# A change to a kernel

A Trainium2 kernel in raw Bass. Each change is traced through the code before it is run; then its result is given, and at the end why.

## The inputs

From the reference program:

~~~python
D_MODEL = 1024
BATCH = 1
SEQ = 512
DEPTH = 2
N_A_LAYERS = DEPTH // 2
N_B_LAYERS = DEPTH - N_A_LAYERS
N_HEADS = 8
A_HEAD_DIM = 64
A_QK_WIDTH = N_HEADS * 2 * A_HEAD_DIM
A_V_WIDTH = N_HEADS * 2 * A_HEAD_DIM
B_GROUPS = ((128, 1), (512, 4), (2048, 16))
B_NUM_GROUPS = len(B_GROUPS)
B_HEAD_DIM = 64
B_QK_WIDTH = B_NUM_GROUPS * N_HEADS * B_HEAD_DIM
B_OUT_WIDTH = N_HEADS * B_HEAD_DIM
Q_BLOCK = 128
REL_BUCKETS = 32
REL_MAX_EXACT = 16
REL_MAX_DIST = 2048
MOE_GROUPS = 4
MOE_EXPERTS_PER_GROUP = 8
MOE_EXPERTS = MOE_GROUPS * MOE_EXPERTS_PER_GROUP
MOE_TOP_K = 2
MOE_HIDDEN = 512
MOE_BLOCK = 128
EPS = 1e-6
kernel_name = 'hybrid_yoco_diffattn_dilated_hmoe'
_drawn_inputs = setup_inputs
def setup_inputs(seed: int = 0) -> dict:
    key = jax.random.key(seed)
    ks = jax.random.split(key, 28)
    D = D_MODEL
    def nrm(k, shape, scale):
        return jax.random.normal(k, shape, jnp.float32) * scale
    def gain(k, shape):
        return 1.0 + 0.02 * jax.random.normal(k, shape, jnp.float32)
    return {
        'x': nrm(ks[0], (BATCH, SEQ, D), 1.0),
        'c': nrm(ks[1], (BATCH, D), 1.0),
        'rel_bias': nrm(ks[2], (REL_BUCKETS, N_HEADS), 0.5),
        'ada_w': nrm(ks[3], (DEPTH, D, 6 * D), 0.02),
        'ada_b': nrm(ks[4], (DEPTH, 6 * D), 0.02),
        'norm_attn': gain(ks[5], (DEPTH, D)),
        'norm_ffn': gain(ks[6], (DEPTH, D)),
        'a_w_qkv': nrm(ks[7], (N_A_LAYERS, D, 2 * A_QK_WIDTH + A_V_WIDTH), D ** -0.5),
        'a_q_norm': gain(ks[8], (N_A_LAYERS, A_HEAD_DIM)),
        'a_k_norm': gain(ks[9], (N_A_LAYERS, A_HEAD_DIM)),
        'a_lambda': nrm(ks[10], (N_A_LAYERS, 4, A_HEAD_DIM), 0.1),
        'a_subln': gain(ks[11], (N_A_LAYERS, 2 * A_HEAD_DIM)),
        'a_w_o': nrm(ks[12], (N_A_LAYERS, A_V_WIDTH, D), A_V_WIDTH ** -0.5),
        'kv_norm': gain(ks[13], (D,)),
        'kv_ada_w': nrm(ks[14], (D, 2 * D), 0.02),
        'kv_ada_b': nrm(ks[15], (2 * D,), 0.02),
        'kv_w': nrm(ks[16], (D, 2 * B_QK_WIDTH), D ** -0.5),
        'kv_k_norm': gain(ks[17], (B_NUM_GROUPS, B_HEAD_DIM)),
        'b_w_q': nrm(ks[18], (N_B_LAYERS, D, B_QK_WIDTH), D ** -0.5),
        'b_q_norm': gain(ks[19], (N_B_LAYERS, B_NUM_GROUPS, B_HEAD_DIM)),
        'b_w_o': nrm(ks[20], (N_B_LAYERS, B_OUT_WIDTH, D), B_OUT_WIDTH ** -0.5),
        'moe_w_group': nrm(ks[21], (DEPTH, D, MOE_GROUPS), D ** -0.5),
        'moe_b_group': nrm(ks[22], (DEPTH, MOE_GROUPS), 0.01),
        'moe_w_expert': nrm(ks[23], (DEPTH, D, MOE_EXPERTS), D ** -0.5),
        'moe_b_expert': nrm(ks[24], (DEPTH, MOE_EXPERTS), 0.01),
        'moe_w_gate': nrm(ks[25], (DEPTH, MOE_EXPERTS, D, MOE_HIDDEN), D ** -0.5),
        'moe_w_up': nrm(ks[26], (DEPTH, MOE_EXPERTS, D, MOE_HIDDEN), D ** -0.5),
        'moe_w_down': nrm(ks[27], (DEPTH, MOE_EXPERTS, MOE_HIDDEN, D), MOE_HIDDEN ** -0.5),
    }
def setup_inputs(seed=0):
    import zlib
    import numpy as np
    out = dict(_drawn_inputs(seed))
    spreads = {}
    factors = {'norm_attn': 7.802,
     'a_q_norm': 8.0,
     'a_k_norm': 6.35,
     'a_subln': 3.907,
     'kv_norm': 8.0,
     'kv_ada_b': 6.49,
     'kv_k_norm': 8.0,
     'b_q_norm': 8.0,
     'moe_b_group': 3.868,
     'moe_b_expert': 5.536}
    for name, (base, spread) in spreads.items():
        noise = np.random.default_rng([zlib.crc32(name.encode()), seed]).standard_normal(out[name].shape)
        drawn = base * np.exp(spread * noise) if base else spread * noise
        out[name] = jnp.asarray(drawn.astype(out[name].dtype))
    for name, factor in factors.items():
        out[name] = (out[name] * factor).astype(out[name].dtype)
    return out
~~~

## The kernel

This version passes the check below. Parts that the changes do not touch are left out, as marked.

~~~python
import math
from contextlib import ExitStack
import numpy as np
import concourse.bass as bass
from concourse import mybir
F32 = mybir.dt.float32
I32 = mybir.dt.int32
ALU = mybir.AluOpType
ACT = mybir.ActivationFunctionType
AX = mybir.AxisListType
ds = bass.ds
P = 128
D = 1024
S = 512
LAYERS = 2
KC = D // P
TC = S // P
# ... lines 18 to 21 left out
NG, PER_G, E, HID = 4, 8, 32, 512
NR = NG + E
# ... lines 24 to 30 left out
FALL = FDIST + 2 * P
C_ID, C_TRI, C_ONE = 0, 128, 256
C_IE, C_IG, C_AID, C_IOTA = 384, 416, 420, 428
# ... lines 34 to 42 stand in the diff
WIDE = 10
NB = WIDE + (E - WIDE) // 2
COLS = [0, 1] + [c for i in range(FIXED, WIDE) for c in (i, WIDE + i - FIXED)] + list(range(2 * WIDE - FIXED, NB))
# ... lines 46 to 86 left out
    out, at = [], 0
# ... lines 88 to 147 left out
        self.eng, self.sem, self.base, self.n, self.it, self.per = eng, sem, 0, 0, 0, 0
# ... lines 149 to 159 left out
        self.sem, self.base = sem, base
    def __call__(self, value):
        return self.sem, value + self.base
def program(nc, t, const, masks, buckets, out):
    with ExitStack() as ctx:
        def sb(name, shape, dt=F32):
            return ctx.enter_context(nc.sbuf_tensor(name, shape, dt))
        def sem(name):
            return ctx.enter_context(nc.semaphore(name))
        def dram(name, shape, dt=F32):
            return nc.dram_tensor(name, shape, dt, kind="Internal").ap()
        ring = sb("ring", [P, RING, KC * HALF])
        X = sb("X", [P, TC * D])
        XN = sb("XN", [P, TC * D])
        HT = sb("HT", [P, KC * S])
        T = sb("T", [P, H * S])
        V = sb("V", [P, TC * GROUPS * HALF])
        W = sb("W", [P, 3840])
# ... lines 178 to 183 stand in the diff
        lamw = sb("lamw", [P, 8])
        nlam = sb("nlam", [P, 1])
        rw = sb("rw", [P, KC * NR])
        rbias = sb("rbias", [P, NR])
        small = sb("small", [P, 48])
        small2 = sb("small2", [P, 40])
        gates = sb("gates", [P, 2, TC])
        tokc, dstc = sb("tokc", [P, 2], I32), sb("dstc", [P, 2], I32)
        pause = sb("pause", [P, 1])
        flag = sb("flag", [P, 1], I32)
        tok = sb("tok", [P, NB], I32)
        dst = sb("dst", [P, NB], I32)
        eid = sb("eid", [P, E], I32)
        psum = ctx.enter_context(nc.psum_tensor("psum", [P, 8 * 512], F32))
        bank = [psum[:, 512 * i:512 * (i + 1)] for i in range(8)]
# ... lines 199 to 201 left out
        x3 = X[:, :].rearrange("p (c n) -> p c n", c=TC)
        xn3 = XN[:, :].rearrange("p (c n) -> p c n", c=TC)
        ht3 = HT[:, :].rearrange("p (k s) -> p k s", k=KC)
        rw3 = rw[:, :].rearrange("p (k n) -> p k n", k=KC)
        vw = [D, GROUPS * HALF]
        val = [V[:, 0:TC * w].rearrange("p (c n) -> p c n", c=TC) for w in vw]
        T3 = T[:, :].rearrange("p (h s) -> p h s", h=H)
        mods, kvm = (modall[:, 0:48], modall[:, 64:112]), modall[:, 48:64]
        fb_d = dram("bias_scratch", [H, FALL])
        xn_d = [dram(f"xn_scratch{l}", [S, D]) for l in range(LAYERS)]
        ys_d = [dram(f"expert_rows{l}", [2 * S, D]) for l in range(LAYERS)]
        w_in = [sem(f"w_in{i}") for i in range(RING)]
# ... lines 214 to 220 stand in the diff
        out_done = sem("out_done")
        counts = dict(
            ss_ready=TC, rms_arg=TC, rms_root=TC, xn_ready=TC, xt_pe=KC, ht_ready=KC,
            proj_pe=UNITS0, proj_free=UNITS0, sq_ready=16, ms_pe=16, q_root=16, qk_pe=0, qk_t=0,
            s_pe=STEPS0, logits=STEPS0, exps=STEPS0, probs=STEPS0, pt_pe=STEPS0, pt=STEPS0,
# ... lines 226 to 232 stand in the diff
        turns = dict(gath=[16 * ((NB + 1) // 2), 16 * (NB // 2)], scat=[16 * ((NB + 1) // 2), 16 * (NB // 2)])
        sems = {n: sem(n) for n in counts}
        sems2 = {n: [sem(f"{n}{i}") for i in range(2)] for n in turns}
# ... lines 236 to 241 left out
        RS = W[:, 3072:3072 + S]
# ... lines 243 to 245 left out
        OU = XN[:, :].rearrange("p (k t n) -> p k t n", k=2, t=4)
# ... lines 247 to 249 left out
        ACC = [W[:, 2560 + HALF * i:2560 + HALF * (i + 1)] for i in range(2)]
# ... lines 251 to 255 left out
        HALF_ACC = [W[:, 2048 + 256 * i:2304 + 256 * i] for i in range(4)]
# ... lines 257 to 272 left out
        sm = [dict(**{n: Signal(sems[n], l * k) for n, k in counts.items()},
                              **{n: [Signal(x, l * k[i]) for i, x in enumerate(sems2[n])] for n, k in turns.items()})
              for l in range(LAYERS)]
# ... lines 276 to 278 left out
        ov = [dict(**{n: Signal(sem(f"ov_{n}_{l}"), int(n in ov_from_one)) for n in ov_names})
              for l in range(LAYERS)]
# ... lines 281 to 283 left out
        def half_slot(i):
            return ring[:, 5, 2048 * (i % 2):2048 * (i % 2 + 1)].rearrange("p (k n) -> p k n", k=KC)
        def slot3(n, k=KC):
# ... lines 287 to 295 stand in the diff
        block = ctx.enter_context(nc.Block())
        @block.sync
        def _(sp):
            def used(n):
                kind, l, i = ORDER[n]
                s = sm[l]
                if kind == "mod" and i < 4:
                    sp.wait_ge(mod_pe, i + 1)
                elif kind == "mod":
                    sp.wait_ge(mod_sum, i - 3)
                elif kind == "half":
                    sp.wait_ge(half_sum, i + 1)
                elif kind == "wo":
                    sp.wait_ge(*s["wo_pe"](TC * (i + 1) if l == 0 else 2 * TC))
                elif kind == "v" and l == 0:
                    sp.wait_ge(*s["proj_pe"](UNIT_AT["v", i, 3] + 1))
                elif kind == "v":
                    sp.wait_ge(*s["proj_pe"](TC * (i + 1)))
                elif kind == "kq" and l == 0:
                    sp.wait_ge(*s["proj_pe"](UNIT_AT["q", 2 * i + 1] + 1))
                elif kind == "kq":
                    sp.wait_ge(*s["qk_pe"](6 * (2 * (i // GROUPS) + 1) + 2 * (i % GROUPS) + 2))
                elif MOE_ORDER[i][1] == "d":
                    sp.wait_ge(*s["dn_pe"](2 * MOE_ORDER[i][0] + 2))
                else:
                    sp.wait_ge(*s["gu_pe"](2 * MOE_ORDER[i][0] + 1 + (MOE_ORDER[i][1] == "u")))
# ... lines 322 to 324 left out
            def load(n, src, k=KC):
                slot_free(n)
                sp.dma_start(slot3(n, k), src).then_inc(w_in[SLOT[n]], 16)
            def columns(w, b):
                return w[:, b * HALF:(b + 1) * HALF].rearrange("(k p) n -> p k n", p=P)
            for l in range(LAYERS):
                for n, (kind, layer, i) in enumerate(ORDER):
# ... lines 332 to 336 left out
                    elif kind == "half":
# ... lines 338 to 342 left out
                        sp.dma_start(half_slot(i), t["ada_w"][1][:, at:at + 256].rearrange("(k p) n -> p k n", p=P)).then_inc(half_in[i % 2], 16)
# ... lines 344 to 361 left out
                for i, (p, kind, half) in enumerate(MOE_ORDER):
# ... lines 363 to 365 left out
                    elif kind == "g":
                        if r == FIXED:
                            sp.wait_ge(*sm[l]["eid_ready"](1))
                        expert[r] = sp.value_load(eid[0:1, r:r + 1], min_val=0, max_val=E - 1)
                    g, u, d = expert_weights(l, expert[r])
                    if l == 1 and i == 2:
                        sp.wait_ge(*sm[1]["qk_pe"](N_TILES))
                    elif l == 1 and i == 3:
                        sp.wait_ge(*sm[1]["s_pe"](N_STEPS))
                    elif l == 1 and i == 4:
                        sp.wait_ge(*sm[1]["pt_pe"](N_STEPS))
                    if kind == "d":
# ... lines 378 to 384 stand in the diff
                    sp.wait_ge(*sm[l]["dn_pe"](2 * NB))
                    for b in range(OV_ROUNDS):
                        with sp.Fori(0, E) as e:
# ... lines 388 to 395 stand in the diff
                sp.wait_ge(*sm[1]["x_new"](c + 1))
                sp.dma_start(out[0, c * P:(c + 1) * P, :], x3[:, c, :]).then_inc(out_done, 16)
            sp.wait_ge(out_done, 16 * TC)
        @block.gpsimd
        def _(pool):
            step = Steps(pool, pool_s)
            pool.dma_start(x3, t["x"][0].rearrange("(c p) n -> p c n", p=P)).then_inc(x_in, 16)
            for o in ov:
# ... lines 404 to 410 left out
            for l in range(LAYERS):
                s, o = sm[l], ov[l]
                def gate_diag(to, cols):
                    pool.tensor_tensor(to, ident.unsqueeze(1).broadcast_to([P, KC, P]),
                                       cols.unsqueeze(2).broadcast_to([P, KC, P]), ALU.mult).then_inc(s["diag"].sem, 1)
                if l == 0:
                    pool.wait_ge(*s["s_pe"](STEPS0))
                    pool.dma_start(x3, t["x"][0].rearrange("(c p) n -> p c n", p=P)).then_inc(s["x_re_in"].sem, 16)
                    pool.wait_ge(mod_col, N_MOD0)
                    pool.wait_ge(*s["logits"](STEPS0))
                    pool.wait_ge(*s["proj_free"](UNITS0))
# ... lines 422 to 429 stand in the diff
                pool.dma_start(xn_d[l].rearrange("(c p) n -> p c n", p=P), xn3).then_inc(s["xn_out"].sem, 16)
                pool.wait_ge(*s["y_added"](2 * TC))
                pool.memset(V[:, 0:2 * D], 0.0).then_inc(s["g_zero"].sem, 1)
                pool.wait_ge(*s["xn_out"](16))
                pool.wait_ge(*s["route_pe"](1))
# ... lines 435 to 442 left out
                def gather(rows, b, signal):
                    pool.indirect_dma_start(V[:, b * D:(b + 1) * D], None, xn_d[l],
# ... lines 445 to 466 left out
                with pool.If(most > 0):
                    main_step, step = step, Steps(pool, o["step"].sem)
                    pool.wait_ge(*o["tok"](OV_ROUNDS))
                    for b in range(OV_ROUNDS):
                        with pool.Fori(0, E) as e:
# ... lines 472 to 478 left out
                            step(pool.tensor_copy(dstc[:, 0:1], dst_ov[:, ds(e + b * E, 1)]))
# ... lines 480 to 485 left out
                for c in range(TC):
                    if c >= 3:
                        pool.wait_ge(*s["comb_free"](c - 2))
                    at = V[:, (c % 3) * 2 * D:(c % 3 + 1) * 2 * D].rearrange("p (k n) -> p k n", k=2)
                    pool.dma_start(at, ys_d[l].rearrange("(k c p) n -> c p k n", k=2, p=P)[c]).then_inc(rows_in[c], 16)
        @block.scalar
        def _(act):
# ... lines 493 to 499 stand in the diff
            for at, src in vecs:
                act.dma_start(W[at:at + src.shape[0], 0:P], src).then_inc(vec_in, 16)
            for at, src in ((V_QG, t["a_q_norm"]), (V_KG, t["a_k_norm"])):
                for i in range(2):
                    act.dma_start(W[at:at + 1, i * DH:(i + 1) * DH], src).then_inc(vec_in, 16)
            for at, src in ((V_BQ, t["b_q_norm"][0]), (V_BK, t["kv_k_norm"])):
                for i in range(2):
# ... lines 507 to 512 stand in the diff
            act.wait_ge(setup_dve, 1)
            act.activation(cact[:, :], colV[:, V_C:V_C + KC], ACT.Silu).then_inc(setup_act, 1)
            act.wait_ge(setup_dve, 3)
            act.activation(lamw[:, 2:4], lamw[:, 0:2], ACT.Exp).then_inc(setup_act, 1)
            for l in range(LAYERS):
                s, o = sm[l], ov[l]
                mod, scl = mods[l], scls[:, l]
                def root(arg, done, c):
                    act.wait_ge(*arg(c + 1))
                    act.activation(small[:, 8 + c:9 + c], small[:, 4 + c:5 + c], ACT.Sqrt).then_inc(done.sem, 1)
                for c in range(TC):
                    if l == 0 and c == 0:
                        act.wait_ge(x_in, 16)
# ... lines 526 to 530 left out
                    act.activation(junk, x3[:, c, :], ACT.Square, accum_out=small[:, c:c + 1]).then_inc(s["ss_ready"].sem, 1)
# ... lines 532 to 534 left out
                if l == 0:
# ... lines 536 to 540 left out
                    act.wait_ge(mod_ready, 1)
                    for k in range(KC):
                        act.wait_ge(*s["xt_pe"](k + 1))
                        act.activation(ht3[:, k, :], bank[2 + k % 4], ACT.Identity,
                                       bias=mod[:, k:k + 1], scale=scl[:, 0, k:k + 1]).then_inc(s["ht_ready"].sem, 1)
# ... lines 546 to 558 left out
                    def step_exps(x):
                        p, b = probs0(x), 4 * (x % 2)
                        act.wait_ge(*s["logits"](x + 1))
                        for j, (h, c, at, n) in enumerate(segments(x)):
                            for i in range(2):
                                total = S0[:, c, h:h + 1] if i == 0 else small2[:, b // 2 + j:b // 2 + j + 1]
                                ins = act.activation(p[:, i, at:at + n], p[:, i, at:at + n], ACT.Exp, scale=-1.0,
                                                     bias=small[:, 16 + b + 2 * j + i:17 + b + 2 * j + i], accum_out=total)
# ... lines 567 to 579 left out
                    def sub_root(p):
                        act.wait_ge(*s["sub_arg"](p + 1))
                        step(act.activation(small[:, 32:40], small[:, 24:32], ACT.Ln))
                        act.activation(small[:, 32:40], small[:, 32:40], ACT.Exp, scale=-0.5).then_inc(s["sub_root"].sem, 1)
                    def head_out(h):
                        act.wait_ge(*s["ot_pe"](h + 1))
                        act.activation(OT0[h], bank[(2, 2, 2, 2, 2, 2, 5, 7)[h]], ACT.Identity,
                                       scale=colV[:, V_SUB:V_SUB + 1]).then_inc(s["ot_ready"].sem, 1)
# ... lines 588 to 621 left out
                else:
                    act.add_instruction(mybir.InstLoadActFuncSet(name=nc.get_next_instruction_name(), act_func_set_id=LN_EXP_SET))
                    for k in range(KC):
                        act.wait_ge(*s["xt_pe"](k + 1))
                        act.activation(ht3[:, k, :], bank[4 + k % 4], ACT.Identity, bias=kvm[:, k:k + 1],
                                       scale=scl[:, 2, k:k + 1]).then_inc(s["ht_ready"].sem, 1)
# ... lines 628 to 659 left out
                    def step_out(x):
                        hp, i = divmod(x, 4)
                        act.wait_ge(*s["o_pe"](x + 1))
                        to = OU[:, i // 2, hp, :]
# ... lines 664 to 686 left out
                for c in range(TC):
                    act.wait_ge(*s["y_added"](TC + c + 1))
                    if c:
                        act.wait_ge(*s["ss2"](c))
                    act.activation(W[:, 1024:1024 + D], x3[:, c, :], ACT.Square,
                                   accum_out=small[:, c:c + 1]).then_inc(s["ss2"].sem, 1)
# ... lines 693 to 695 left out
                for k in range(KC):
# ... lines 697 to 699 left out
                    act.activation(ht3[:, k, :], bank[4 + k % 4][:, :], ACT.Identity,
                                   bias=mod[:, 24 + k:25 + k], scale=scl[:, 1, k:k + 1]).then_inc(s["ht2"].sem, 1)
                act.wait_ge(*s["route_e"](1))
                act.activation(small2[:, 20:36], small2[:, 20:36], ACT.Exp).then_inc(s["route_e_done"].sem, 1)
                act.wait_ge(*s["route_e"](2))
                act.activation(small2[:, 36:40], small2[:, 36:40], ACT.Exp).then_inc(s["route_e_done"].sem, 1)
# ... lines 706 to 713 left out
                def rows_t(e, b):
                    for r in range(2):
# ... lines 716 to 718 left out
                        for q in range(4):
                            k = 4 * r + q
                            ins = act.activation(V[:, 2 * D + b * D + k * P:2 * D + b * D + (k + 1) * P],
                                                 bank[0][:, q * P:(q + 1) * P], ACT.Identity,
                                                 bias=mod[:, 24 + k:25 + k], scale=scl[:, 1, k:k + 1])
# ... lines 724 to 730 left out
                def y_half(e, b):
# ... lines 732 to 734 left out
                    act.activation(HT[:, b * D:b * D + HALF], bank[6][:, :], ACT.Identity).then_inc(s["y_evac"].sem, 1)
# ... lines 736 to 746 left out
                with act.If(most > 0):
                    for bb in range(OV_ROUNDS):
                        with act.Fori(0, E) as e:
                            u0 = bb * E
                            for r in range(2):
                                act.wait_ge(*o["xr_pe"](e * 2 + (2 * u0 + r + 1)))
                                for q in range(4):
                                    k = 4 * r + q
                                    ins = act.activation(V[:, 2 * D + k * P:2 * D + (k + 1) * P],
                                                         bank[0][:, q * P:(q + 1) * P], ACT.Identity,
                                                         bias=mod[:, 24 + k:25 + k], scale=scl[:, 1, k:k + 1])
                                ins.then_inc(o["xr_t"].sem, 1)
                            act.wait_ge(*o["gu_pe"](e * 2 + (2 * u0 + 1)))
                            act.activation(V[:, 4 * D:4 * D + HALF], bank[2][:, :], ACT.Silu).then_inc(o["silu"].sem, 1)
# ... lines 761 to 763 left out
        def _(dve):
            step = Steps(dve, dve_s)
            dve.wait_ge(setup_pe, 1)
            dve.tensor_copy(colV[:, :], bank[0][:, 0:V_END]).then_inc(setup_dve, 1)
# ... lines 768 to 772 left out
            dve.tensor_copy(colA[:, :], bank[1][:, 0:96]).then_inc(setup_dve, 1)
# ... lines 774 to 784 left out
            dve.wait_ge(bias_in, 32)
# ... lines 786 to 789 left out
            for l in range(LAYERS):
                s, o = sm[l], ov[l]
                mod, scl = mods[l], scls[:, l]
# ... lines 793 to 810 stand in the diff
                        if k == 0:
                            ins = dve.tensor_scalar(acc, w[:, 0, :], cact[:, 0:1], None, ALU.mult)
                        else:
                            ins = dve.scalar_tensor_tensor(acc, w[:, k, :], cact[:, k:k + 1], acc, ALU.mult, ALU.add)
                        if k < KC - 1:
                            step(ins)
                    if ks[-1] == KC - 1:
                        ins.then_inc(signal, 1)
                def half_columns(u):
# ... lines 820 to 829 stand in the diff
                def top_of(to, scores, table, to_max):
                    return dve.tensor_tensor_reduce(to, scores, table, -1.0, -NEG, ALU.add, ALU.min, to_max)
                if l == 0:
                    norm(s["ss_ready"], s["rms_arg"], s["rms_root"], s["xn_ready"])
# ... lines 834 to 840 stand in the diff
                            dve.wait_ge(*s["proj_pe"](n + 1))
                            if n == UNIT_AT["v", 0, 0]:
                                dve.wait_ge(setup_pe, 11)
                            dve.tensor_copy(val[0][:, c, HALF * g:HALF * (g + 1)], bank[n % 2]).then_inc(s["proj_free"].sem, 1)
                        else:
# ... lines 846 to 849 left out
                            gain = V_QG if kind == "q" else V_KG
                            dve.scalar_tensor_tensor(tile0(h, kind == "q"), bank[n % 2], colV[:, gain:gain + 1], RS0,
                                                     ALU.mult, ALU.mult).then_inc(s["proj_free"].sem, 1)
                    def step_mix(x):
# ... lines 854 to 856 left out
                        for j, (h, c, at, n) in enumerate(segs):
# ... lines 858 to 884 left out
                    def sub_norm(p):
                        dve.wait_ge(*s["sub_root"](p + 1))
                        v4 = xn3[:, :, 2 * P * p:2 * P * (p + 1)].rearrange("p c (h n) -> p c h n", h=2)
                        arg, y, u = small[:, 24:32], small[:, 32:40], small2[:, 24:32]
# ... lines 889 to 899 left out
                    for n in range(UNITS0 + 6):
# ... lines 901 to 914 left out
                            sub_norm(SUB_AT[n])
                        if n < TAIL and n in STEP_AT:
# ... lines 917 to 925 stand in the diff
                        dve.wait_ge(*s["ht_ready"](k + 1))
                        dve.tensor_scalar(HTQ[:, k, :], bank[4 + k % 4], scl[:, 0, k:k + 1], mod[:, k:k + 1], ALU.mult, ALU.add).then_inc(q_ht, 1)
                    for u in range(GROUPS * TC):
# ... lines 929 to 931 left out
                        for i in HALVES_AT[u]:
# ... lines 933 to 935 left out
                            mod_sum_of(HALF_ACC[i % 4], half_slot(i), range(KC), half_sum)
                        if u >= 2:
                            half_columns(u - 2)
# ... lines 939 to 945 stand in the diff
                        dve.wait_ge(*s["q_root"](n + 1))
                        if n >= 12:
                            dve.wait_ge(*s["s_pe"](4 * (n // 6 - 1)))
                        to, a, b = kq_tile(n), bank[n % 2], RS
                        if g:
                            to, a, b = by_residue(to), a.rearrange("p (n r) -> p n r", r=4), b.rearrange("p (n r) -> p n r", r=4)
                        dve.scalar_tensor_tensor(to, a, colV[:, gain:gain + 1], b, ALU.mult, ALU.mult).then_inc(s["qk_t"].sem, 1)
# ... lines 953 to 1010 left out
                for u in range(2 * TC):
                    hf, c = divmod(u, TC)
                    cols = slice(hf * HALF, (hf + 1) * HALF)
                    dve.wait_ge(*s["wo_pe"](u + 1))
# ... lines 1015 to 1023 stand in the diff
                EQ = W[:, 144:272].rearrange("p (c n) -> p c n", c=TC)
                EQG = W[:, 144:160].rearrange("p (c n) -> p c n", c=TC)
# ... lines 1026 to 1038 left out
                gmax, gidx, m1, i1, m2, i2 = (small2[:, 0:4], small2[:, 4:8], small2[:, 8:12], small2[:, 12:16],
                                              small2[:, 16:20], small[:, 0:4])
# ... lines 1041 to 1057 left out
                dve.tensor_tensor(eg, gl, over(gmax, NG), ALU.subtract).then_inc(s["route_e"].sem, 1)
# ... lines 1059 to 1070 left out
                dve.tensor_tensor(M3, OH[0], OH[1], ALU.add).then_inc(s["picked"].sem, 1)
                dve.tensor_tensor(e21, m2, m1, ALU.subtract).then_inc(s["route_e"].sem, 1)
                dve.wait_ge(*s["route_e_done"](1))
                step(dve.tensor_reduce(gsum, eg, AX.X, ALU.add))
                step(dve.reciprocal(gw, gsum))
                dve.wait_ge(*s["route_e_done"](2))
# ... lines 1077 to 1084 left out
                dve.wait_ge(*s["rank_pe"](1))
# ... lines 1086 to 1112 left out
                dve.tensor_reduce(pen[:, 0:1], BIG[:, 0, :], AX.X, ALU.max).then_inc(s["ranks_read"].sem, 1)
# ... lines 1114 to 1121 left out
                dve.wait_ge(*s["ranks_read"](1))
# ... lines 1123 to 1140 left out
                def hidden_t(e, b):
# ... lines 1142 to 1144 left out
                    dve.tensor_copy(V[:, 5 * D + b * HALF:5 * D + (b + 1) * HALF], bank[1][:, :]).then_inc(s["hid_t"].sem, 1)
                def y_half(e, b):
# ... lines 1147 to 1150 left out
                    dve.tensor_copy(HT[:, b * D + HALF:(b + 1) * D], bank[7][:, :]).then_inc(s["y_evac"].sem, 1)
# ... lines 1152 to 1158 left out
                with dve.If(most > 0):
# ... lines 1160 to 1178 left out
                    for bb in range(OV_ROUNDS):
                        with dve.Fori(0, E) as e:
# ... lines 1181 to 1186 left out
                            dve.tensor_copy(V[:, 5 * D:5 * D + HALF], bank[1][:, :]).then_inc(o["hid_t"].sem, 1)
                            dve.wait_ge(*o["y"](e * 2 + (2 * u0 + 1)))
                            dve.tensor_copy(HT[:, HALF:D], bank[7][:, :]).then_inc(o["y"].sem, 1)
                dve.wait_ge(*s["gate_row"](4))
                for c in range(TC):
# ... lines 1192 to 1197 left out
                    dve.tensor_tensor(x3[:, c, :], x3[:, c, :], r0, ALU.add).then_inc(s["x_new"].sem, 1)
# ... lines 1199 to 1206 left out
                if l == 0:
                    mean_square(n1["ss_ready"], n1["rms_arg"], TC - 1)
                    for c in range(TC - 2, TC):
                        normalised(n1["rms_root"], n1["xn_ready"], c)
        @block.tensor
        def _(pe):
            pe.wait_ge(const_in, 16)
            pe.wait_ge(vec_in, 16 * N_VEC)
            pe.transpose(bank[0][:, 0:V_END], W[0:V_END, 0:P], ident[0:V_END, 0:V_END]).then_inc(setup_pe, 1)
# ... lines 1216 to 1220 left out
            def mod_reduce(i):
                acc = ACC[i % 2]
                if i < 4:
                    pe.wait_ge(mod_part, i + 1)
                else:
# ... lines 1226 to 1232 stand in the diff
                n = AT["mod", 0, i]
                arrived(pe, n)
                if i >= 2:
                    pe.wait_ge(mod_part, i - 1)
                for r in range(2):
                    for q in range(4):
                        k = 4 * r + q
                        ins = pe.matmul(bank[4 + i % 2][32 * q:32 * (q + 1), :], W[:, 2048 + 32 * k:2048 + 32 * (k + 1)],
                                        slot3(n)[:, k, :], start=(r == 0), stop=(r == 1))
# ... lines 1242 to 1245 left out
            for l in range(LAYERS):
                s, o = sm[l], ov[l]
# ... lines 1248 to 1390 left out
                else:
                    pe.wait_ge(*s["xn_ready"](TC))
                    for k in range(KC):
# ... lines 1394 to 1396 left out
                        for c in range(TC):
                            ins = pe.transpose(bank[4 + k % 4][:, c * P:(c + 1) * P], xn3[:, c, k * P:(k + 1) * P], ident)
                        ins.then_inc(s["xt_pe"].sem, 1)
                    def half_reduce(u):
                        if u == 0:
                            pe.wait_ge(q_ht, KC)
                        if u >= 1:
                            pe.wait_ge(half_col, u)
                        for i in HALVES_AT[u]:
# ... lines 1406 to 1412 stand in the diff
                        g, c = divmod(u, TC)
                        n = AT["v", 1, g]
                        if c == 0:
# ... lines 1416 to 1418 left out
                        for k in range(KC):
# ... lines 1420 to 1424 left out
                            ins = pe.matmul(bank[u % 4], rows, slot3(n)[:, k, :], start=(k == 0), stop=(k == KC - 1))
# ... lines 1426 to 1543 left out
                    w3 = slot3(AT["wo", 1, 0], 4)
# ... lines 1545 to 1552 left out
                pe.wait_ge(*s["xn2"](TC))
                for k in range(KC):
                    if k >= 4:
                        pe.wait_ge(*s["ht2"](k - 3))
                    for c in range(TC):
# ... lines 1558 to 1564 stand in the diff
                        ins = pe.matmul(bank[0][:, c * NR:(c + 1) * NR], ht3[:, k, c * P:(c + 1) * P],
                                        rw3[:, k, :], start=(k == 0), stop=(k == KC - 1))
                ins.then_inc(s["route_pe"].sem, 1)
                pe.wait_ge(*s["picked"](1))
# ... lines 1569 to 1576 left out
                ins.then_inc(s["rank_pe"].sem, 1)
# ... lines 1578 to 1594 left out
                pe.wait_ge(*s["ranks_read"](1))
# ... lines 1596 to 1667 left out
                with pe.If(most > 0):
# ... lines 1669 to 1679 left out
                    for bb in range(OV_ROUNDS):
                        with pe.Fori(0, E) as e:
# ... lines 1682 to 1691 left out
                            for i in range(2):
                                for k in range(KC):
                                    ins = pe.matmul(bank[2 + 2 * i][:, :], V[:, 2 * D + k * P:2 * D + (k + 1) * P],
                                                    slot3(i)[:, k, :], start=(k == 0), stop=(k == KC - 1))
                                ins.then_inc(o["gu_pe"].sem, 1)
                            pe.wait_ge(*o["hid"](e + (u0 + 1)))
                            for k in range(4):
                                ins = pe.transpose(bank[1][:, k * P:(k + 1) * P],
                                                   V[:, 4 * D + k * P:4 * D + (k + 1) * P], ident)
                            ins.then_inc(o["hid_pe"].sem, 1)
                            pe.wait_ge(*o["hid_t"](e + (u0 + 1)))
                            for hf in range(2):
                                for k in range(4):
                                    ins = pe.matmul(bank[6 + hf][:, :], V[:, 5 * D + k * P:5 * D + (k + 1) * P],
                                                    slot3(2, 4)[:, k, hf * HALF:(hf + 1) * HALF],
# ... lines 1707 to 1713 stand in the diff
        'b_w_q', 'b_q_norm', 'b_w_o', 'moe_w_group', 'moe_b_group', 'moe_w_expert', 'moe_b_expert',
        'moe_w_gate', 'moe_w_up', 'moe_w_down']
def kernel(**inputs):
# ... lines 1717 to 1727 left out
    out = nc.dram_tensor("out_0_dram", (1, S, D), F32, kind="ExternalOutput").ap()
# ... lines 1729 to 1731 left out
~~~

## The check

Each version is built for the chip and then run in the instruction-level simulator with its race detector on. The run must end, and the outputs must be finite and agree with the reference within bounds. A version can fail by a data race, a semaphore race, a deadlock, NaN or inf, wrong values, a read of memory that it has not written, or a refusal by the build. The simulator fills memory that was never written with NaN and refuses most reads of bytes that still belong to an earlier tile. The race detector takes semaphore waits and drains, with what follows from them, as order. Queue order serves between TensorE's matmuls and transposes, except in the row-tile case below; on another engine it does not order a compute instruction's write after an earlier compute instruction's read, whatever the distance. It also counts as data races, when nothing orders them, two engines on one PSUM bank and 32-partition quadrant, reads included; two matmuls from different row tiles of one tiling mode into one bank and quadrant; and two Pool instructions in which different Q7 cores both read or both write the same 16 partitions, the cores being counted from each operand's start partition. A wait on an engine's compute instruction covers its earlier compute instructions. Most reads of SBUF or PSUM bytes last written under another tensor's name are refused, padding included.

## Change 1, to the kernel above

~~~diff
--- before.py
+++ after.py
@@ -34,9 +34,9 @@
 C_KEY, C_THR, C_NUM, C_MEAN, C_EPS, C_32 = 556, 588, 610, 642, 770, 771
 C_END = 772
 M_BAND, M_SAME, M_FLIP, M_END = 0, 128, 256, 384
-V_C, V_NA, V_NF, V_KN, V_KAB = 0, 8, 24, 40, 48
-V_QG, V_KG, V_SUB, V_BQ, V_BK = 64, 65, 66, 67, 70
-V_END = 73
+V_C, V_NA, V_KN, V_KAB = 0, 8, 24, 32
+V_QG, V_KG, V_SUB, V_BQ, V_BK = 48, 49, 50, 51, 54
+V_END = 57
 N_MOD = 12 + 4 + 12
 MOE_BLOCKS = 3 * E
 FIXED = 2
@@ -178,6 +178,7 @@
         C = sb("C", [P, C_END])
         colA = sb("colA", [P, LAYERS * 48])
         colV = sb("colV", [P, V_END])
+        colF = sb("colF", [P, LAYERS * 3 * KC])
         cact = sb("cact", [P, KC])
         modall = sb("modall", [P, 4 * N_MOD])
         scls = sb("scls", [P, LAYERS, 3, KC])
@@ -214,7 +215,7 @@
         mod_pe, mod_part, mod_sum, half_sum = sem("mod_pe"), sem("mod_part"), sem("mod_sum"), sem("half_sum")
         mod_red, mod_col, half_red, half_col = sem("mod_red"), sem("mod_col"), sem("half_red"), sem("half_col")
         mod_ready = sem("mod_ready")
-        const_in, x_in, vec_in, bias_in = sem("const_in"), sem("x_in"), sem("vec_in"), sem("bias_in")
+        const_in, x_in, vec_in, bias_in, col_in = sem("const_in"), sem("x_in"), sem("vec_in"), sem("bias_in"), sem("col_in")
         setup_pe, setup_dve, setup_act = sem("setup_pe"), sem("setup_dve"), sem("setup_act")
         fb_out, hank_in = sem("fb_out"), sem("hank_in")
         dve_s, act_s, pool_s = sem("dve_step"), sem("act_step"), sem("pool_step")
@@ -226,7 +227,7 @@
             o_pe=STEPS0, o_out=STEPS0, sub_arg=4, sub_root=4, sub_ready=4, ot_pe=H, ot_ready=H,
             wo_pe=2 * TC, y_added=2 * TC, x_re_in=16, diag=2, gate_pe=2, gate_row=4,
             ss2=TC, arg2=TC, root2=TC, xn2=TC, xt2_pe=KC, ht2=KC, xn_out=16,
-            rw_in=64, route_pe=1, route_e=2, route_e_done=2, picked=1, rank_pe=1, ranks_read=1,
+            rw_in=96, route_pe=1, route_e=2, route_e_done=2, picked=1, rank_pe=1, ranks_read=1,
             tab_f=1, tab_pe=1, tok_ready=1, eid_ready=1, flag_ready=1, g_zero=1,
             xr_pe=2 * NB, xr_t=2 * NB, gu_pe=2 * NB, silu=NB, hid=NB, hid_pe=NB, hid_t=NB, dn_pe=2 * NB,
             y_evac=2 * NB, scat_all=1, comb_free=TC, x_new=TC)
@@ -287,9 +288,11 @@
             return slot(n).rearrange("p (k m) -> p k m", k=k)
         def arrived(eng, n):
             eng.wait_ge(w_in[SLOT[n]], ARRIVED[n])
+        def by_pairs(a):
+            return a.rearrange("(a p j) -> p a j", p=P, j=2)
         def expert_weights(l, e):
-            g = t["moe_w_gate"][l, ds(e, 1)].rearrange("o (k p) n -> p (o k) n", p=P)
-            u = t["moe_w_up"][l, ds(e, 1)].rearrange("o (k p) n -> p (o k) n", p=P)
+            g = t["moe_w_gate"][l, ds(e, 1)].rearrange("o (a p j) n -> p (o a) (j n)", p=P, j=2)
+            u = t["moe_w_up"][l, ds(e, 1)].rearrange("o (a p j) n -> p (o a) (j n)", p=P, j=2)
             d = t["moe_w_down"][l, ds(e, 1)].rearrange("o (k p) n -> p (o k) n", p=P)
             return g, u, d
         turned = [sm[1]["pt"], sm[1]["probs"]]
@@ -378,7 +381,7 @@
                         load(m + i, d, k=4)
                         del expert[r]
                     else:
-                        load(m + i, g if kind == "g" else u)
+                        load(m + i, g if kind == "g" else u, k=4)
                 sp.wait_ge(*sm[l]["flag_ready"](1))
                 most = sp.value_load(flag[0:1, 0:1], min_val=0, max_val=S)
                 with sp.If(most > 0):
@@ -388,8 +391,8 @@
                             u0 = b * E
                             g, u, d = expert_weights(l, e)
                             sp.wait_ge(*ov[l]["dn_pe"](e + u0))
-                            sp.dma_start(slot3(0), g).then_inc(ov[l]["w"].sem, 16)
-                            sp.dma_start(slot3(1), u).then_inc(ov[l]["w"].sem, 16)
+                            sp.dma_start(slot3(0, 4), g).then_inc(ov[l]["w"].sem, 16)
+                            sp.dma_start(slot3(1, 4), u).then_inc(ov[l]["w"].sem, 16)
                             sp.dma_start(slot3(2, 4), d).then_inc(ov[l]["w"].sem, 16)
                     sp.wait_ge(*ov[l]["dn_pe"](OV_ROUNDS * E))
             for c in range(TC):
@@ -422,8 +425,10 @@
                 else:
                     pool.wait_ge(*s["logits"](N_STEPS))
                 gate_diag(ga_diag[l], mods[l][:, 16:24])
-                pool.dma_start(rw3[:, :, 0:NG], t["moe_w_group"][l].rearrange("(k p) n -> p k n", p=P)).then_inc(s["rw_in"].sem, 16)
-                pool.dma_start(rw3[:, :, NG:NR], t["moe_w_expert"][l].rearrange("(k p) n -> p k n", p=P)).then_inc(s["rw_in"].sem, 16)
+                for j in range(2):
+                    pool.dma_start(rw3[:, j::2, 0:NG], t["moe_w_group"][l].rearrange("(a p j) n -> j p a n", p=P, j=2)[j]).then_inc(s["rw_in"].sem, 16)
+                for j in range(2):
+                    pool.dma_start(rw3[:, j::2, NG:NR], t["moe_w_expert"][l].rearrange("(a p j) n -> j p a n", p=P, j=2)[j]).then_inc(s["rw_in"].sem, 16)
                 pool.dma_start(rbias[:, 0:NG], t["moe_b_group"][l:l + 1, :].broadcast_to([P, NG])).then_inc(s["rw_in"].sem, 16)
                 pool.dma_start(rbias[:, NG:NR], t["moe_b_expert"][l:l + 1, :].broadcast_to([P, E])).then_inc(s["rw_in"].sem, 16)
                 pool.wait_ge(*s["xn2"](TC))
@@ -493,7 +498,6 @@
             act.dma_start(C[:, :], const).then_inc(const_in, 16)
             vecs = [(V_C, t["c"].rearrange("b (k p) -> (b k) p", p=P)),
                     (V_NA, t["norm_attn"].rearrange("l (k p) -> (l k) p", p=P)),
-                    (V_NF, t["norm_ffn"].rearrange("l (k p) -> (l k) p", p=P)),
                     (V_KN, t["kv_norm"].rearrange("(k p) -> k p", p=P)),
                     (V_KAB, t["kv_ada_b"].rearrange("(k p) -> k p", p=P)),
                     (V_SUB, t["a_subln"])]
@@ -507,6 +511,10 @@
                     act.dma_start(W[at:at + GROUPS, i * DH:(i + 1) * DH], src).then_inc(vec_in, 16)
             act.dma_start(W[0:96, P:2 * P], t["ada_b"].rearrange("l (j p) -> (l j) p", p=P)).then_inc(vec_in, 16)
             act.dma_start(W[:, 256:512], t["a_lambda"].rearrange("o i n -> o (i n)").broadcast_to([P, 256])).then_inc(vec_in, 16)
+            for l in range(LAYERS):
+                for i, src in enumerate((t["ada_b"][l, 3 * D:4 * D], t["ada_b"][l, 4 * D:5 * D], t["norm_ffn"][l])):
+                    at = (3 * l + i) * KC
+                    act.dma_start(colF[:, at:at + KC].rearrange("p (a j) -> p a j", j=2), by_pairs(src)).then_inc(col_in, 16)
             act.dma_start(flip, masks[:, M_FLIP:M_FLIP + P]).then_inc(vec_in, 16)
             act.dma_start(V[0:BUCKETS + 1, 4096:4096 + FALL], buckets).then_inc(bias_in, 16)
             act.dma_start(V[0:BUCKETS, 4096 + FALL:4096 + FALL + H], t["rel_bias"]).then_inc(bias_in, 16)
@@ -793,18 +801,21 @@
                 def mean_square(sq, arg, c):
                     dve.wait_ge(*sq(c + 1))
                     dve.tensor_scalar(small[:, 4 + c:5 + c], small[:, c:c + 1], 1.0 / D, EPS, ALU.mult, ALU.add).then_inc(arg.sem, 1)
-                def normalised(root, ready, c):
+                def normalised(root, ready, c, pairs=False):
                     dve.wait_ge(*root(c + 1))
                     step(dve.reciprocal(small[:, 12 + c:13 + c], small[:, 8 + c:9 + c]))
-                    dve.tensor_scalar(xn3[:, c, :], x3[:, c, :], small[:, 12 + c:13 + c], None, ALU.mult).then_inc(ready.sem, 1)
-                def norm(sq, arg, root, ready):
+                    to, x = xn3[:, c, :], x3[:, c, :]
+                    if pairs:
+                        to, x = to.rearrange("p (a j q) -> p a j q", j=2, q=P), x.rearrange("p (a q j) -> p a j q", j=2, q=P)
+                    dve.tensor_scalar(to, x, small[:, 12 + c:13 + c], None, ALU.mult).then_inc(ready.sem, 1)
+                def norm(sq, arg, root, ready, pairs=False):
                     for c in range(TC):
                         mean_square(sq, arg, c)
                         if c:
-                            normalised(root, ready, c - 1)
-                    normalised(root, ready, TC - 1)
+                            normalised(root, ready, c - 1, pairs)
+                    normalised(root, ready, TC - 1, pairs)
                 def scales(scl, which, at, gain):
-                    return dve.scalar_tensor_tensor(scl[:, which, :], at, 1.0, colV[:, gain:gain + KC],
+                    return dve.scalar_tensor_tensor(scl[:, which, :], at, 1.0, gain,
                                                     ALU.add, ALU.mult)
                 def mod_sum_of(acc, w, ks, signal):
                     for k in ks:
@@ -820,10 +831,13 @@
                     i, n = HALVES_AT[u][0], 2 * len(HALVES_AT[u])
                     at = 4 * N_MOD0 + 2 * i
                     dve.wait_ge(half_red, u + 1)
-                    dve.tensor_tensor(modall[:, at:at + n], bank[6][:, at:at + n], colA[:, at - 16:at - 16 + n], ALU.add).then_inc(half_col, 1)
+                    bias = colF[:, 3 * KC + 2 * (i - 4):3 * KC + 2 * (i - 4) + n] if 4 <= i < 12 else colA[:, at - 16:at - 16 + n]
+                    dve.tensor_tensor(modall[:, at:at + n], bank[6][:, at:at + n], bias, ALU.add).then_inc(half_col, 1)
                 def mod_columns(i):
                     dve.wait_ge(mod_red, i + 1)
-                    bias = (colA[:, 4 * i:4 * i + 4] if i < 12 else
+                    if i == 6:
+                        dve.wait_ge(col_in, 16 * 3 * LAYERS)
+                    bias = (colF[:, 4 * (i - 6):4 * (i - 5)] if 6 <= i < 10 else colA[:, 4 * i:4 * i + 4] if i < 12 else
                             colV[:, V_KAB + 4 * (i - 12):V_KAB + 4 * (i - 11)] if i < 16 else
                             colA[:, 48 + 4 * (i - 16):48 + 4 * (i - 15)])
                     dve.tensor_tensor(modall[:, 4 * i:4 * i + 4], bank[6][:, 4 * i:4 * i + 4], bias, ALU.add).then_inc(mod_col, 1)
@@ -834,7 +848,7 @@
                     for i in range(4):
                         mod_columns(i)
                     dve.wait_ge(mod_col, 4)
-                    scales(scl, 0, mod[:, 8:16], V_NA).then_inc(mod_ready, 1)
+                    scales(scl, 0, mod[:, 8:16], colV[:, V_NA:V_NA + KC]).then_inc(mod_ready, 1)
                     def unit_out(n):
                         if UNIT[n][0] == "v":
                             _, g, c = UNIT[n]
@@ -917,9 +931,9 @@
                             step_top(STEP_AT[n])
                         if n == 25:
                             dve.wait_ge(mod_col, N_MOD0)
-                            scales(scl, 1, mod[:, 32:40], V_NF)
+                            scales(scl, 1, mod[:, 32:40], colF[:, 2 * KC:3 * KC])
                             for which, at, gain in ((2, kvm[:, 8:16], V_KN), (0, mods[1][:, 8:16], V_NA + KC)):
-                                ins = scales(scls[:, 1], which, at, gain)
+                                ins = scales(scls[:, 1], which, at, colV[:, gain:gain + KC])
                             ins.then_inc(mod_ready, 1)
                 else:
                     for k in range(KC):
@@ -939,7 +953,7 @@
                     for u in (10, 11):
                         half_columns(u)
                     dve.wait_ge(half_col, GROUPS * TC)
-                    scales(scl, 1, mod[:, 32:40], V_NF + KC).then_inc(mod_ready, 1)
+                    scales(scl, 1, mod[:, 32:40], colF[:, 5 * KC:6 * KC]).then_inc(mod_ready, 1)
                     def tile_norm(n):
                         g, kind = (n % 6) // 2, n % 2
                         gain = (V_BQ if kind else V_BK) + g
@@ -1015,9 +1029,9 @@
                     step(dve.tensor_tensor(W[:, 0:HALF], bank[(WO_BANK if l == 0 else (0, 1, 2, 3) * 2)[u]], ga_row[l][:, cols], ALU.mult))
                     dve.tensor_tensor(x3[:, c, cols], x3[:, c, cols], W[:, 0:HALF], ALU.add).then_inc(s["y_added"].sem, 1)
                     dve.wait_ge(*s["y_added"](u + 1))
-                norm(s["ss2"], s["arg2"], s["root2"], s["xn2"])
+                norm(s["ss2"], s["arg2"], s["root2"], s["xn2"], pairs=True)
                 dve.wait_ge(*s["route_pe"](1))
-                dve.wait_ge(*s["rw_in"](64))
+                dve.wait_ge(*s["rw_in"](96))
                 A = 2 * TC
                 LG = W[:, 0:TC * NR].rearrange("p (c n) -> p c n", c=TC)
                 gl, el = LG[:, :, 0:NG], LG[:, :, NG:NR]
@@ -1226,7 +1240,8 @@
                     pe.wait_ge(mod_sum, i - 3)
                 pe.wait_ge(mod_col, i)
                 for j in range(4):
-                    ins = pe.matmul(bank[6][:, 4 * i + j:4 * i + j + 1], acc[:, j * P:(j + 1) * P],
+                    by_two = slice(2 * P * (j // 2) + j % 2, 2 * P * (j // 2 + 1), 2)
+                    ins = pe.matmul(bank[6][:, 4 * i + j:4 * i + j + 1], acc[:, by_two if 6 <= i < 10 else slice(j * P, (j + 1) * P)],
                                     C[:, C_32:C_32 + 1] if i < 4 else ones[:, 0:1], start=True, stop=True)
                 ins.then_inc(mod_red, 1)
             for i in range(4):
@@ -1406,7 +1421,7 @@
                             at = 4 * N_MOD0 + 2 * i
                             pe.wait_ge(half_sum, i + 1)
                             for j in range(2):
-                                ins = pe.matmul(bank[6][:, at + j:at + j + 1], HALF_ACC[i % 4][:, j * P:(j + 1) * P],
+                                ins = pe.matmul(bank[6][:, at + j:at + j + 1], HALF_ACC[i % 4][:, slice(j, 2 * P, 2) if 4 <= i < 12 else slice(j * P, (j + 1) * P)],
                                                 ones[:, 0:1], start=True, stop=True)
                         ins.then_inc(half_red, 1)
                     for u in range(GROUPS * TC):
@@ -1558,7 +1573,7 @@
                         ins = pe.transpose(bank[4 + k % 4][:, c * P:(c + 1) * P], xn3[:, c, k * P:(k + 1) * P], ident)
                     ins.then_inc(s["xt2_pe"].sem, 1)
                 pe.wait_ge(*s["ht2"](KC))
-                pe.wait_ge(*s["rw_in"](64))
+                pe.wait_ge(*s["rw_in"](96))
                 pe.wait_ge(*s["y_added"](2 * TC))
                 for c in range(TC):
                     for k in range(KC):
@@ -1707,7 +1722,7 @@
                                                     start=(k == 0), stop=(k == 3))
                             ins.then_inc(o["dn_pe"].sem, 1)
                     pe.wait_ge(*o["y"](2 * OV_ROUNDS * E))
-N_VEC = 6 + 4 + 4 + 3
+N_VEC = 5 + 4 + 4 + 3
 WO_BANK = (0, 1, 6, 2, 3, 4, 0, 1)
 _INS = ['x', 'c', 'rel_bias', 'ada_w', 'ada_b', 'norm_attn', 'norm_ffn', 'a_w_qkv', 'a_q_norm', 'a_k_norm',
         'a_lambda', 'a_subln', 'a_w_o', 'kv_norm', 'kv_ada_w', 'kv_ada_b', 'kv_w', 'kv_k_norm',
~~~

### Trace

1. Hunks in order.
- `V_*`: `V_NF` goes, `V_END` 73→57.
- `colF` [P, 48] added.
- Semaphore `col_in` added.
- `rw_in` count 64→96.
- `by_pairs` added; the gate/up source becomes `p (o a) (j n)`.
- SP main and overflow loads of g and u use k=4.
- Pool: router weights in four DMAs with `j::2`.
- ACT: the `V_NF` vector goes, six `colF` DMAs come.
- DVE: `normalised`/`norm` get `pairs`; `scales` takes an AP; `half_columns` and `mod_columns` choose `colF`; the four `scales` call sites change; `norm(..., pairs=True)`; wait 96.
- PE: stride-2 stationary slices in `mod_reduce` and `half_reduce`; wait 96; `N_VEC` 17→16.

2. Vector rows. c takes 0..7, norm_attn 8..23, `V_KN` 24..31, `V_KAB` 32..47, then 48, 49, 50, 51..53 and 54..56. The end is 57, with no overlap and no gap, so `W[0:V_END, 0:P]` is fully written before the transpose. DMA count: 5 in `vecs`, 2·2 gains, 2·2 group gains, then ada_b, a_lambda and flip, giving 16. `N_VEC = 5 + 4 + 4 + 3` is 16, so PE's wait equals what arrives.

3. Space. Taking `HALF` 512, `H` 8, `GROUPS` 3 and `RING` 6 (their definitions are left out; `half_slot` names slot 5), the large tensors are 98304 + 4·16384 + 24576 + 15360 = 203776 bytes. The small ones are about 6.6 KB, so about 210.4 KB of about 212,800 bytes. The change adds 192 and removes 64 bytes. With that ring size the margin is over 2 KB; the passing code was only 128 bytes smaller.

4. The new feature order: chunk k = 2a+j, partition p holds feature 256a+2p+j. In `normalised`, `to` is `p (a j q) -> p a j q`, strides 256, 128, 1; `x` is `p (a q j) -> p a j q`, strides 256, 1, 2. Column 0 takes feature 0, column 1 feature 2, column 128 feature 1, column 1023 (a=3, j=1, q=127) feature 1023. Three free dims per operand, both fp32 in SBUF, equal shapes. PE then transposes `xn3[:, c, k * P:(k + 1) * P]`, so row q of chunk k is feature 256a+2q+j.

5. Does anything else read the permuted XN in natural order? `xn_d[l]` receives it and the gather takes whole rows, so `rows_t` and the overflow ACT code see the same order with `bias=mod[:, 24 + k:25 + k], scale=scl[:, 1, k:k + 1]`. The attention norms, `norm(s["ss_ready"], ...)` and `normalised(n1[...], ..., c)`, keep `pairs=False`. X stays natural, as does the residual.

6. Gate and up weights. Source row 256a+2p+j lies at row·512, so (j n) is one run of 1024 floats. `slot3(n, 4)` is [P, 4, 1024], the source is [P, 4, 1024]. PE reads `slot3(i)` as [P, 8, 512]: chunk k begins at 512k = 1024a+512j, which is feature 256a+2p+j. This matches step 4. Last: a=3, j=1 at 3584..4095, in the 4096-element slot. The overflow pair `slot3(0, 4)`, `slot3(1, 4)` is read the same way. The down weights contract over hidden units, untouched.

7. Router weights. `rw3[:, j::2, 0:NG]` is [P, 4, 4]; the source `j p a n` at [j] is [P, 4, 4] from rows 256a+2p+j. j=0 fills k 0, 2, 4, 6 and j=1 fills 1, 3, 5, 7. The expert pair does the same with 32 columns. DMAs: 2+2+2 = 6, 96 increments. Both waits are 96, and `Signal(sems[n], l * k)` gives layer 1 a base of 96, final 192. Could a partial count pass? Six DMAs in a layer raise at most 96, so 96 needs all of them. The Pool waits in front stay where they were.

8. Layer 0 modulation. Columns 24..39 come from i=6..9. At i=6, j=0 the slice is 0:256:2, j=1 is 1:256:2, j=2 is 256:512:2, j=3 is 257:512:2, each 128 elements. Column 24+4(i−6)+j gets feature 512(i−6)+256(j//2)+2m+j%2, so a = 2(i−6)+j//2, right. For i=9, j=3 it is column 39, a=3, j=1. i=10, 11 (the FFN gate) stay natural, as `y` and x3 need. The strided stationary operand steps along the free dimension only, in fp32.

9. Biases. The ACT loop writes `colF` at (3l+i)·8 for i=0..2: shift 0..7, scale 8..15, norm 16..23, then 24..47 for layer 1. `by_pairs` gives [P, 4, 2], and the destination is `p (a j)`, so column 2a+j. i=6 reads 0:4, i=9 reads 12:16. The FFN gain reads `2 * KC:3 * KC` = 16..23 and layer 1 reads 40..47. Each is in place.

10. Is `colF` read before it lands? Readers are all DVE. At i=6 it waits `col_in` for 16·3·2 = 96, all six DMAs' sum. The layer 0 `scales(scl, 1, ...)` runs after `mod_col` reached `N_MOD0`, hence after that wait, and layer 1 reads are later on DVE. The ACT DMAs wait on nothing visible, so no cycle forms.

11. Layer 1 halves. `at = 4 * N_MOD0 + 2 * i`. `scales` needs layer 1 columns 8..15 once `mod_col` is `N_MOD0`, and the rest to column 112 comes in halves; `N_MOD0` = 20 makes `at` 80+2i. Then i=4..11 covers 88..103, mods[1] 24..39. Its definition is left out, but the old `colA[:, at - 16]` agrees with that layout. Bias: i=4 is `colF[24:26]`, i=11 is `colF[38:40]`. PE takes slice(j, 256, 2), columns 2(i−4)+j, feature 256(i−4)+2m+j: correct.

12. Does a pair of halves straddle a boundary? `half_columns` picks the bias by the first i while n may cover two. A pair (3,4) or (11,12) would take a wrong bias. `HALVES_AT` is left out. Sixteen halves over 12 units leave four pairs if none holds more than two; four leading pairs, four trailing pairs or even spacing by floor or ceiling all keep 3|4 and 11|12 apart. No printed line shows a straddle, though this stays unconfirmed.

13. `scales` callers: layer 0 which 0 and 1, layer 1 which 2, 0, 1. All pass AP slices of 8 columns, and `scales` uses `gain` directly. The loop's `colV[:, gain:gain + KC]` covers 24..31 and 16..23, right. The removed `V_NF` has no visible use left, and `mod` 24..39 has no natural-order consumer in print.

14. Weighing. Normalised rows, shift, scale, gain, router and expert weights share one permutation, and only the sum order changes. The riskiest new access is the `colF` read, closed by `dve.wait_ge(col_in, 16 * 3 * LAYERS)`. The remaining doubts are the grouping in `HALVES_AT` and unseen readers. The forecast is a pass.

Verdict before the run: it passes the check (chance of passing: 90 in 100).

### Result

The version passed the check. It also gave the right result on a Trainium2 chip.

## Why change 1 passed

A near version produced NaN or inf:

~~~text
NonfiniteError: psum has 2048 nan elements, 21.91780821917808%
~~~

From that version to this one:

~~~diff
--- before.py
+++ after.py
@@ -35,7 +35,7 @@
 C_END = 772
 M_BAND, M_SAME, M_FLIP, M_END = 0, 128, 256, 384
-V_C, V_NA, V_NF, V_KN, V_KAB = 0, 8, 24, 40, 48
-V_QG, V_KG, V_SUB, V_BQ, V_BK = 64, 65, 66, 67, 70
-V_END = 73
+V_C, V_NA, V_KN, V_KAB = 0, 8, 24, 32
+V_QG, V_KG, V_SUB, V_BQ, V_BK = 48, 49, 50, 51, 54
+V_END = 57
 N_MOD = 12 + 4 + 12
 MOE_BLOCKS = 3 * E
~~~

The easiest place to break is the transpose that turns the vector rows into `colV`. `pe.transpose(bank[0][:, 0:V_END], W[0:V_END, 0:P], ident[0:V_END, 0:V_END])` reads every row below `V_END`, while the change drops the `norm_ffn` entry, the DMA that used to fill rows 24 to 39 of `W`.

The passing version packs the rest with `V_C, V_NA, V_KN, V_KAB = 0, 8, 24, 32` and `V_END = 57`. The rows are 0 to 7, 8 to 23, 24 to 31, 32 to 47, then 48, 49, 50, 51 to 53 and 54 to 56, so each row read has a writer.

The near version keeps `V_NF` at 24, `V_KN` at 40 and `V_END = 73`. Rows 24 to 39 then hold the simulator's NaN. Its message fits: 16 rows become 16 PSUM columns on 128 partitions, or 2048 elements, and 2048 of 128 · 73 = 9344 is 21.9178 %. The message names no instruction, but the count matches this transpose. The rule, that memory never written is NaN, comes from the check's statement; the row map comes from the code. Before the change the `V_NF` DMA filled those rows. What the near version does on a chip was not run.

The trace in hindsight. The forecast was right. Step 2 decided it: it recounted the rows to 57 "with no overlap and no gap" and the 16 vector DMAs against `N_VEC`, which is the point where the near version fails. No conclusion of a step is false, but step 8 mixes two counts: its formula a = 2(i−6)+j//2 gives 7 for i=9, j=3, over shift and scale together, while its a=3 counts within the scale alone. Recounting confirms the 203776 bytes of large tensors, the six router DMAs giving 96, column 39 at i=9, j=3, and the bias slice 38 to 39 at i=11. Step 3 assumed values for `RING`, `HALF`, `H` and `GROUPS`, whose definitions are left out, step 11 inferred `N_MOD0` as 20, and step 12 guessed at `HALVES_AT`. The pass speaks against a harmful straddle of 3|4 or 11|12 and settles the space doubt, because the version built.

To carry over. When an input is removed from a staging tile that one transpose reads whole, recount the row offsets and the end constant, and check that every row below the end still has a writer.
